# Filler matmuls on the tensor engine around the post_mix and mix1 norms

A Trainium2 kernel in raw Bass, reviewed for correctness before it was run.

## The reference

~~~python
import math
import jax, jax.numpy as jnp
from jax import lax
import numpy as np
D_MODEL = 1024
BATCH = 1
SEQ = 512
DEPTH = 1
PLE_DIM = 256
MIX_WIDTH = D_MODEL
ATTN_WIDTH = MIX_WIDTH // 2
SGU_WIDTH = MIX_WIDTH - ATTN_WIDTH
HEAD_DIM = 64
N_ATTN_HEADS = ATTN_WIDTH // HEAD_DIM
N_SGU_GROUPS = 4
SGU_GROUP_DIM = SGU_WIDTH // N_SGU_GROUPS
SGU_CHUNK = 128
DILATION_PAIRS = ((128, 1), (512, 4), (2048, 16))
QBLK = 128
D_FF = ((8 * D_MODEL + 3 * 256 - 1) // (3 * 256)) * 256
PROJ_COLS = 3 * ATTN_WIDTH + 2 * SGU_WIDTH
EPS = 1e-6
NEG = -1e30
def rmsnorm(x, g):
    xf = x.astype(jnp.float32)
    y = xf * lax.rsqrt(jnp.mean(xf * xf, axis=-1, keepdims=True) + EPS)
    return (y * g.astype(jnp.float32)).astype(x.dtype)
def layernorm(x, g, b):
    xf = x.astype(jnp.float32)
    mu = jnp.mean(xf, axis=-1, keepdims=True)
    xc = xf - mu
    y = xc * lax.rsqrt(jnp.mean(xc * xc, axis=-1, keepdims=True) + EPS)
    return (y * g.astype(jnp.float32) + b.astype(jnp.float32)).astype(x.dtype)
def dilated_branch(q, k, v, slopes, window, dilation):
    B, H, S, hd = q.shape
    span = dilation * QBLK
    s_pad = -(-S // span) * span
    M = s_pad // dilation
    nb = M // QBLK
    n_steps = window // dilation
    pad = ((0, 0), (0, 0), (0, s_pad - S), (0, 0))
    def to_blocks(t):
        t = jnp.pad(t, pad).reshape(B, H, M, dilation, hd).transpose(0, 1, 3, 2, 4)
        return t.reshape(B, H, dilation, nb, QBLK, hd)
    def with_prev(t):
        prev = jnp.pad(t, ((0, 0), (0, 0), (0, 0), (1, 0), (0, 0), (0, 0)))[:, :, :, :-1]
        return jnp.concatenate([prev, t], axis=-2)
    qb = to_blocks(q)
    kc = with_prev(to_blocks(k))
    vc = with_prev(to_blocks(v))
    s = jnp.einsum('bhrnqc,bhrnkc->bhrnqk', qb, kc)
    qi = jnp.arange(QBLK)[:, None]
    ki = jnp.arange(2 * QBLK)[None, :]
    steps = QBLK + qi - ki
    blk = jnp.arange(nb)[:, None, None]
    valid = (steps >= 0) & (steps <= n_steps) & (blk * QBLK - QBLK + ki >= 0)
    dist = (jnp.clip(steps, 0, None) * dilation).astype(jnp.float32)
    bias = -slopes[:, None, None] * dist[None]
    s = s + bias[None, :, None, None]
    s = jnp.where(valid[None, None, None], s, NEG)
    mx = jnp.max(s, axis=-1, keepdims=True)
    e = jnp.exp(s - mx)
    den = jnp.sum(e, axis=-1)
    o = jnp.einsum('bhrnqk,bhrnkc->bhrnqc', e, vc) / den[..., None]
    lse = mx[..., 0] + jnp.log(den)
    o = o.reshape(B, H, dilation, M, hd).transpose(0, 1, 3, 2, 4).reshape(B, H, s_pad, hd)[:, :, :S]
    lse = lse.reshape(B, H, dilation, M).transpose(0, 1, 3, 2).reshape(B, H, s_pad)[:, :, :S]
    return o, lse
def dilated_attention(q, k, v):
    B, S, _ = q.shape
    dtype = q.dtype
    def heads(t):
        return t.reshape(B, S, N_ATTN_HEADS, HEAD_DIM).transpose(0, 2, 1, 3).astype(jnp.float32)
    qh = heads(q) * (HEAD_DIM ** -0.5)
    kh, vh = heads(k), heads(v)
    slopes = 2.0 ** (-8.0 * (jnp.arange(N_ATTN_HEADS, dtype=jnp.float32) + 1.0) / N_ATTN_HEADS)
    outs, lses = [], []
    for window, dilation in DILATION_PAIRS:
        o, l = dilated_branch(qh, kh, vh, slopes, window, dilation)
        outs.append(o)
        lses.append(l)
    w = jax.nn.softmax(jnp.stack(lses, axis=0), axis=0)
    out = jnp.sum(w[..., None] * jnp.stack(outs, axis=0), axis=0)
    return out.transpose(0, 2, 1, 3).reshape(B, S, ATTN_WIDTH).astype(dtype)
def spatial_gating(u, z, ln_g, ln_b, w_s, b_s):
    B, S, _ = u.shape
    nc = S // SGU_CHUNK
    u = jax.nn.gelu(u).reshape(B, S, N_SGU_GROUPS, SGU_GROUP_DIM)
    z = jax.nn.gelu(z).reshape(B, S, N_SGU_GROUPS, SGU_GROUP_DIM)
    z = layernorm(z, ln_g, ln_b)
    zc = z.reshape(B, nc, SGU_CHUNK, N_SGU_GROUPS, SGU_GROUP_DIM)
    causal = jnp.tril(jnp.ones((SGU_CHUNK, SGU_CHUNK), dtype=w_s.dtype))
    wm = w_s * causal[None]
    mixed = jnp.einsum('gij,bnjgc->bnigc', wm, zc) + b_s.T[None, None, :, :, None]
    out = u * mixed.reshape(B, S, N_SGU_GROUPS, SGU_GROUP_DIM)
    return out.reshape(B, S, SGU_WIDTH)
def first_inputs(seed: int = 0) -> dict:
    key = jax.random.key(seed)
    ks = jax.random.split(key, 20)
    f32 = jnp.float32
    def nrm(k, shape, scale):
        return jax.random.normal(k, shape, f32) * scale
    def gain(k, shape):
        return 1.0 + 0.05 * jax.random.normal(k, shape, f32)
    L = DEPTH
    return {
        "x": jax.random.normal(ks[0], (BATCH, SEQ, D_MODEL), f32),
        "p": jax.random.normal(ks[1], (DEPTH, BATCH, SEQ, PLE_DIM), f32),
        "ln_pre_mix": gain(ks[2], (L, D_MODEL)),
        "w_in": nrm(ks[3], (L, D_MODEL, PROJ_COLS), D_MODEL ** -0.5),
        "sgu_ln_g": gain(ks[4], (L, SGU_GROUP_DIM)),
        "sgu_ln_b": nrm(ks[5], (L, SGU_GROUP_DIM), 0.02),
        "w_spatial": nrm(ks[6], (L, N_SGU_GROUPS, SGU_CHUNK, SGU_CHUNK), SGU_CHUNK ** -0.5),
        "b_spatial": gain(ks[7], (L, N_SGU_GROUPS, SGU_CHUNK)),
        "attn_out_norm": gain(ks[8], (L, ATTN_WIDTH)),
        "sgu_out_norm": gain(ks[9], (L, SGU_WIDTH)),
        "w_out": nrm(ks[10], (L, MIX_WIDTH, D_MODEL), MIX_WIDTH ** -0.5),
        "ln_post_mix": gain(ks[11], (L, D_MODEL)),
        "ln_pre_ffn": gain(ks[12], (L, D_MODEL)),
        "w_gate_up": nrm(ks[13], (L, D_MODEL, 2 * D_FF), D_MODEL ** -0.5),
        "w_down": nrm(ks[14], (L, D_FF, D_MODEL), D_FF ** -0.5),
        "ln_post_ffn": gain(ks[15], (L, D_MODEL)),
        "w_pe_gate": nrm(ks[16], (L, D_MODEL, D_MODEL), D_MODEL ** -0.5),
        "b_pe_gate": nrm(ks[17], (L, D_MODEL), 0.02),
        "w_pe_proj": nrm(ks[18], (L, PLE_DIM, D_MODEL), PLE_DIM ** -0.5),
    }
def first_block(x, p, ln_pre_mix, w_in, sgu_ln_g, sgu_ln_b, w_spatial, b_spatial,
              attn_out_norm, sgu_out_norm, w_out, ln_post_mix, ln_pre_ffn, w_gate_up,
              w_down, ln_post_ffn, w_pe_gate, b_pe_gate, w_pe_proj):
    h = x
    splits = [ATTN_WIDTH, 2 * ATTN_WIDTH, 3 * ATTN_WIDTH, 3 * ATTN_WIDTH + SGU_WIDTH]
    for i in range(DEPTH):
        a = rmsnorm(h, ln_pre_mix[i])
        proj = a @ w_in[i]
        q, k, v, u, z = jnp.split(proj, splits, axis=-1)
        attn = dilated_attention(q, k, v)
        sgu = spatial_gating(u, z, sgu_ln_g[i], sgu_ln_b[i], w_spatial[i], b_spatial[i])
        groups = jnp.concatenate([rmsnorm(attn, attn_out_norm[i]),
                                  rmsnorm(sgu, sgu_out_norm[i])], axis=-1)
        mixed = groups @ w_out[i]
        h = h + rmsnorm(mixed, ln_post_mix[i])
        f = rmsnorm(h, ln_pre_ffn[i])
        g, up = jnp.split(f @ w_gate_up[i], 2, axis=-1)
        y = (jax.nn.silu(g) * up) @ w_down[i]
        h = h + rmsnorm(y, ln_post_ffn[i])
        gate = jax.nn.sigmoid(h @ w_pe_gate[i] + b_pe_gate[i])
        h = h + gate * (p[i] @ w_pe_proj[i])
    return h
DEPTH_2 = 2
N_MIXERS = 2
N_A_LAYERS = (DEPTH_2 + 1) // 2
N_B_LAYERS = DEPTH_2 // 2
Q_BLOCK = 128
SB_HEADS = 16
SB_HEAD_DIM = D_MODEL // SB_HEADS
DSA_HEADS = 16
DSA_LATENT = 128
DSA_V_DIM = D_MODEL // DSA_HEADS
IDX_HEADS = 8
IDX_DIM = 64
TOPK_MAX = 256
DSA_IN = DSA_HEADS * DSA_LATENT + DSA_LATENT + IDX_HEADS * IDX_DIM + IDX_DIM + IDX_HEADS
NUM_BUCKETS = 32
MAX_DISTANCE = 128
FFN_DIM = 2816
CONV_W = 3
RMS_EPS = 1e-6
NEG_2 = -1e30
def rms_norm(x, g):
    xf = x.astype(jnp.float32)
    y = xf * lax.rsqrt(jnp.mean(xf * xf, axis=-1, keepdims=True) + RMS_EPS)
    return (y * g.astype(jnp.float32)).astype(x.dtype)
def _blocks(a):
    B, S = a.shape[0], a.shape[1]
    a = a.reshape((B, S // Q_BLOCK, Q_BLOCK) + a.shape[2:])
    return jnp.moveaxis(a, 1, 0)
def _unblocks(a):
    a = jnp.moveaxis(a, 0, 1)
    return a.reshape((a.shape[0], a.shape[1] * a.shape[2]) + a.shape[3:])
def t5_bucket(dist):
    n = jnp.maximum(dist, 0)
    max_exact = NUM_BUCKETS // 2
    nf = jnp.maximum(n, 1).astype(jnp.float32)
    large = max_exact + (jnp.log(nf / max_exact) / math.log(MAX_DISTANCE / max_exact)
                         * (NUM_BUCKETS - max_exact)).astype(jnp.int32)
    large = jnp.minimum(large, NUM_BUCKETS - 1)
    return jnp.where(n < max_exact, n, large)
def stick_breaking_attention(h, w_in, w_out):
    B, S, _ = h.shape
    qkv = h @ w_in
    q, k, v = jnp.split(qkv, 3, axis=-1)
    q = q.reshape(B, S, SB_HEADS, SB_HEAD_DIM).astype(jnp.float32) * (SB_HEAD_DIM ** -0.5)
    k = k.reshape(B, S, SB_HEADS, SB_HEAD_DIM).astype(jnp.float32)
    v = v.reshape(B, S, SB_HEADS, SB_HEAD_DIM).astype(jnp.float32)
    key_pos = jnp.arange(S)
    def block(args):
        qb, t0 = args
        t = t0 + jnp.arange(Q_BLOCK)
        z = jnp.einsum('bqhd,bshd->bhqs', qb, k)
        strict = key_pos[None, :] < t[:, None]
        log_keep = jnp.where(strict, jax.nn.log_sigmoid(-z), 0.0)
        suffix = lax.cumsum(log_keep, axis=3, reverse=True) - log_keep
        a = jnp.where(strict, jnp.exp(jax.nn.log_sigmoid(z) + suffix), 0.0)
        return jnp.einsum('bhqs,bshd->bqhd', a, v)
    starts = jnp.arange(S // Q_BLOCK) * Q_BLOCK
    o = _unblocks(lax.map(block, (_blocks(q), starts)))
    return o.reshape(B, S, SB_HEADS * SB_HEAD_DIM).astype(h.dtype) @ w_out
def dsa_attention(h, w_in, q_gain, k_gain, w_uv, w_out, rel_bias):
    B, S, _ = h.shape
    topk = min(TOPK_MAX, S // 4)
    proj = h @ w_in
    o1 = DSA_HEADS * DSA_LATENT
    o2 = o1 + DSA_LATENT
    o3 = o2 + IDX_HEADS * IDX_DIM
    o4 = o3 + IDX_DIM
    q, lat, qi, ki, wi = jnp.split(proj, [o1, o2, o3, o4], axis=-1)
    q = rms_norm(q.reshape(B, S, DSA_HEADS, DSA_LATENT), q_gain).astype(jnp.float32)
    k = rms_norm(lat, k_gain).astype(jnp.float32)
    vals = lat.astype(jnp.float32)
    qi = qi.reshape(B, S, IDX_HEADS, IDX_DIM).astype(jnp.float32)
    ki = ki.astype(jnp.float32)
    wi = wi.astype(jnp.float32) * (IDX_HEADS ** -0.5)
    bidx = jnp.arange(B)[:, None, None]
    key_pos = jnp.arange(S)
    scale = DSA_LATENT ** -0.5
    def block(args):
        qb, qib, wib, t0 = args
        t = t0 + jnp.arange(Q_BLOCK)
        isc = jax.nn.relu(jnp.einsum('bqhd,bsd->bqhs', qib, ki))
        isc = jnp.einsum('bqhs,bqh->bqs', isc, wib)
        causal = key_pos[None, :] <= t[:, None]
        isc = jnp.where(causal[None], isc, NEG_2)
        _, sel = lax.top_k(isc, topk)
        valid = sel <= t[None, :, None]
        kg = k[bidx, sel]
        vg = vals[bidx, sel]
        logits = jnp.einsum('bqhd,bqkd->bqhk', qb, kg) * scale
        bias = rel_bias[t5_bucket(t[None, :, None] - sel)]
        logits = logits + jnp.swapaxes(bias, -1, -2).astype(jnp.float32)
        logits = jnp.where(valid[:, :, None, :], logits, NEG_2)
        p = jax.nn.softmax(logits, axis=-1)
        return jnp.einsum('bqhk,bqkd->bqhd', p, vg)
    starts = jnp.arange(S // Q_BLOCK) * Q_BLOCK
    o_lat = _unblocks(lax.map(block, (_blocks(q), _blocks(qi), _blocks(wi), starts)))
    o = jnp.einsum('bshl,hlv->bshv', o_lat, w_uv.astype(jnp.float32))
    return o.reshape(B, S, DSA_HEADS * DSA_V_DIM).astype(h.dtype) @ w_out
def conv_ffn(h, w_up, conv_w, conv_b, w_down):
    S = h.shape[1]
    u = h @ w_up
    up = jnp.pad(u, ((0, 0), (CONV_W - 1, 0), (0, 0)))
    y = conv_b
    for j in range(CONV_W):
        y = y + up[:, j:j + S] * conv_w[j]
    gate, val = jnp.split(y, 2, axis=-1)
    return (jax.nn.silu(gate) * val) @ w_down
def second_inputs(seed: int = 0) -> dict:
    key = jax.random.key(seed)
    ks = jax.random.split(key, 20)
    f32 = jnp.float32
    D = D_MODEL
    def nrm(k, shape, s):
        return jax.random.normal(k, shape, f32) * s
    return {
        'x': nrm(ks[0], (BATCH, SEQ, D), 1.0),
        'c': nrm(ks[1], (BATCH, D), 1.0),
        'ada_w': nrm(ks[2], (DEPTH_2, D, 6 * D), 0.5 * D ** -0.5),
        'ada_b': nrm(ks[3], (DEPTH_2, 6 * D), 0.01),
        'norm_mix': 1.0 + nrm(ks[4], (DEPTH_2, D), 0.05),
        'norm_ffn': 1.0 + nrm(ks[5], (DEPTH_2, D), 0.05),
        'sb_w_in': nrm(ks[6], (N_A_LAYERS, D, 3 * SB_HEADS * SB_HEAD_DIM), D ** -0.5),
        'sb_w_out': nrm(ks[7], (N_A_LAYERS, SB_HEADS * SB_HEAD_DIM, D), (SB_HEADS * SB_HEAD_DIM) ** -0.5),
        'dsa_w_in': nrm(ks[8], (N_B_LAYERS, D, DSA_IN), D ** -0.5),
        'dsa_q_norm': 1.0 + nrm(ks[9], (N_B_LAYERS, DSA_LATENT), 0.05),
        'dsa_k_norm': 1.0 + nrm(ks[10], (N_B_LAYERS, DSA_LATENT), 0.05),
        'dsa_w_uv': nrm(ks[11], (N_B_LAYERS, DSA_HEADS, DSA_LATENT, DSA_V_DIM), DSA_LATENT ** -0.5),
        'dsa_w_out': nrm(ks[12], (N_B_LAYERS, DSA_HEADS * DSA_V_DIM, D), (DSA_HEADS * DSA_V_DIM) ** -0.5),
        'rel_bias': nrm(ks[13], (NUM_BUCKETS, DSA_HEADS), 0.5),
        'ffn_w_up': nrm(ks[14], (DEPTH_2, D, 2 * FFN_DIM), D ** -0.5),
        'ffn_conv_w': nrm(ks[15], (DEPTH_2, CONV_W, 2 * FFN_DIM), CONV_W ** -0.5),
        'ffn_conv_b': nrm(ks[16], (DEPTH_2, 2 * FFN_DIM), 0.01),
        'ffn_w_down': nrm(ks[17], (DEPTH_2, FFN_DIM, D), FFN_DIM ** -0.5),
    }
def second_block(x, c, ada_w, ada_b, norm_mix, norm_ffn, sb_w_in, sb_w_out, dsa_w_in,
              dsa_q_norm, dsa_k_norm, dsa_w_uv, dsa_w_out, rel_bias, ffn_w_up,
              ffn_conv_w, ffn_conv_b, ffn_w_down):
    cond = jax.nn.silu(c)
    for i in range(DEPTH_2):
        mod = cond @ ada_w[i] + ada_b[i]
        sh1, sc1, g1, sh2, sc2, g2 = [m[:, None, :] for m in jnp.split(mod, 6, axis=-1)]
        h = rms_norm(x, norm_mix[i]) * (1.0 + sc1) + sh1
        j = i // N_MIXERS
        if i % N_MIXERS == 0:
            mix = stick_breaking_attention(h, sb_w_in[j], sb_w_out[j])
        else:
            mix = dsa_attention(h, dsa_w_in[j], dsa_q_norm[j], dsa_k_norm[j],
                                dsa_w_uv[j], dsa_w_out[j], rel_bias)
        x = x + g1 * mix
        h = rms_norm(x, norm_ffn[i]) * (1.0 + sc2) + sh2
        x = x + g2 * conv_ffn(h, ffn_w_up[i], ffn_conv_w[i], ffn_conv_b[i], ffn_w_down[i])
    return x
def setup_inputs(seed=0):
    out = dict(first_inputs(seed))
    for name, value in second_inputs(seed + 1).items():
        if name != "x":
            out[name + "_2"] = value
    return out
def reference(
    x, p, ln_pre_mix, w_in, sgu_ln_g, sgu_ln_b, w_spatial, b_spatial, attn_out_norm,
    sgu_out_norm, w_out, ln_post_mix, ln_pre_ffn, w_gate_up, w_down, ln_post_ffn, w_pe_gate,
    b_pe_gate, w_pe_proj, c_2, ada_w_2, ada_b_2, norm_mix_2, norm_ffn_2, sb_w_in_2, sb_w_out_2,
    dsa_w_in_2, dsa_q_norm_2, dsa_k_norm_2, dsa_w_uv_2, dsa_w_out_2, rel_bias_2, ffn_w_up_2,
    ffn_conv_w_2, ffn_conv_b_2, ffn_w_down_2,
):
    x = first_block(
        x, p, ln_pre_mix, w_in, sgu_ln_g, sgu_ln_b, w_spatial, b_spatial, attn_out_norm,
        sgu_out_norm, w_out, ln_post_mix, ln_pre_ffn, w_gate_up, w_down, ln_post_ffn, w_pe_gate,
        b_pe_gate, w_pe_proj,
    )
    return second_block(
        x, c_2, ada_w_2, ada_b_2, norm_mix_2, norm_ffn_2, sb_w_in_2, sb_w_out_2, dsa_w_in_2,
        dsa_q_norm_2, dsa_k_norm_2, dsa_w_uv_2, dsa_w_out_2, rel_bias_2, ffn_w_up_2,
        ffn_conv_w_2, ffn_conv_b_2, ffn_w_down_2,
    )
_drawn_inputs = setup_inputs
def setup_inputs(seed=0):
    import zlib
    import numpy as np
    out = dict(_drawn_inputs(seed))
    spreads = {}
    factors = {'sgu_ln_g': 3.478,
     'sgu_ln_b': 6.822,
     'b_pe_gate': 8.0,
     'ada_b_2': 6.372,
     'norm_mix_2': 6.356,
     'norm_ffn_2': 4.896,
     'dsa_q_norm_2': 8.0,
     'dsa_k_norm_2': 8.0,
     'rel_bias_2': 5.067,
     'ffn_conv_b_2': 8.0}
    for name, (base, spread) in spreads.items():
        noise = np.random.default_rng([zlib.crc32(name.encode()), seed]).standard_normal(out[name].shape)
        drawn = base * np.exp(spread * noise) if base else spread * noise
        out[name] = __import__('jax').numpy.asarray(drawn.astype(out[name].dtype))
    for name, factor in factors.items():
        out[name] = (out[name] * factor).astype(out[name].dtype)
    return out
~~~

## The kernel before

This version passed the check below.

Parts that the change does not touch are left out, as marked.

~~~python
from contextlib import ExitStack
import math
import numpy as np
import concourse.bass as bass
from concourse import mybir
F32 = mybir.dt.float32
F32R = mybir.dt.float32r
BF16 = mybir.dt.bfloat16
U32 = mybir.dt.uint32
ACT = mybir.ActivationFunctionType
ALU = mybir.AluOpType
P = 128
S = 512
D = 1024
DC = D // P
TT = S // P
ATT = 512
A_HEADS, A_HD = 8, 64
GROUPS = 4
FF = 2816
FC = FF // P
PLE = 256
B_HEADS, B_HD = 16, 64
D_HEADS, D_LAT, D_V = 16, 128, 64
IDX_HEADS, IDX_DIM = 8, 64
TOPK = 128
BUCKETS, MAX_DIST = 32, 128
EPS = 1e-6
NEG = -1e30
TAKEN = -3e38
BLOCK = D
RAW = 4
SPLIT = 4
X_PARTS = 4
MOD = 6 * DC
SPAN = 640
ADA_STEP = 12
ADA_TURN = 12
ADA_LAST = (range(72, 75), range(75, 78))
AHEAD = 2
PHASES = [("z", 4), ("u", 4), ("q", 4), ("k", 4), ("v", 4), ("out1", 8), ("gu1", 2 * FC), ("down1", FC),
# ... lines 42 to 48 left out
N_BLOCKS = _n
COUNT = dict(PHASES)
TILES = [("z", "act", 4), ("u", "dve", 4), ("q", "dve", 4), ("k", "dve", 4), ("v", "act", 2), ("v_late", "dve", 2), ("out1", "act", 8),
# ... lines 52 to 59 left out
TOKENS_AT = {"z": 0, "bv": 3}
SPLITS = [("pre_mix", 8), ("sgu", 4), ("attn", 4), ("pre_ffn", 8), ("down1", FC), ("p", 2), ("pe_gate", 8), ("mix0", 16),
          ("battn", 8), ("ffn0", 16), ("down2", FC), ("mix1", 8), ("dattn", 8), ("ffn1", 16), ("down3", FC)]
POOL_HIGHS = {"battn": (1, 3, 5)}
SPLIT_AT, _n = {}, 0
# ... lines 65 to 67 left out
POOL_LOWS = {"battn": (1, 3, 5), "mix1": (1, 3, 5, 7)}
# ... lines 69 to 76 left out
NORM_GROUPS = {"pre_mix": (8,), "sgu": (4,), "attn": (4,), "post_mix": (7, 1), "pre_ffn": (8,),
               "post_ffn": (6, 1, 1), "mix0": (7, 1), "ffn0": (7, 1), "mix1": (6, 1, 1), "ffn1": (7, 1)}
NORM_CHUNKS = {name: sum(groups) for name, groups in NORM_GROUPS.items()}
HALVED = ("mix0", "ffn0", "ffn1")
HALF = S // 2
HALF_PIECES = 4 + 2 * 4
EARLY_SHARED = 2
GATES_SHARED = 3
# ... lines 85 to 97 left out
X_AT = {"post_mix": 0, "post_ffn": 5, "pe_gate": 13, "out2": 25, "down2": 37, "out3": 45, "down3": 57}
X_POOL = (1, 3, 5)
T_AT = {"sgu": 0, "attn": 4, "mix0": 8, "ffn0": 24, "mix1": 40, "ffn1": 48}
HALF_AT = {"pe_gate": 0, "out2": 4, "out3": 8}
VECS = [("ln_pre_mix", 8), ("attn_out_norm", 4), ("sgu_out_norm", 4), ("ln_post_mix", 8), ("ln_pre_ffn", 8),
# ... lines 103 to 108 left out
N_VECS = _n
CONSTS = ["ident", "ones", "upper", "causal", "strict"]
def two_blocks(nc, x_in, p_in, vecs_in, stream_in, ada_in, consts_in, bias_in, onehot_in, rel_in,
               sgu_g_in, sgu_b_in, bs_in, ws_in, c_in, scratch, out):
    ctx = ExitStack()
    def sb(name, shape, dt=F32, stack=None):
        return (stack or ctx).enter_context(nc.sbuf_tensor(name, shape, dt))
    def sem(name):
        return ctx.enter_context(nc.semaphore(name))
    with ctx:
# ... lines 119 to 139 left out
        ident_b = sb("ident_b", [P, P], BF16)
        strict_b = sb("strict_b", [P, P], BF16)
        mods = sb("mods", [P, 2 * MOD])
        gains = sb("gains", [P, 4, DC])
# ... lines 144 to 170 left out
        two_banks = [ctx.enter_context(nc.psum_tensor(f"bank{i}", [P, 2, S], F32)) for i in range(0, 8, 2)]
# ... lines 172 to 202 left out
        gain_landed, first_kept, first_spread, gated = sem("gain_landed"), sem("first_kept"), sem("first_spread"), sem("gated")
        zeroed, half_high, half_ready = sem("zeroed"), sem("half_high"), sem("half_ready")
        sq_ready, sq_added, group_used = sem("sq_ready"), sem("sq_added"), sem("group_used")
        rms_ready, inverse_step, rstd_ready = sem("rms_ready"), sem("inverse_step"), sem("rstd_ready")
        scaled_ready, hi_ready, lo_ready, lo_pool_ready = sem("scaled_ready"), sem("hi_ready"), sem("lo_ready"), sem("lo_pool_ready")
        x_ready, x_pool_ready = sem("x_ready"), sem("x_pool_ready")
        rstd_kept, hidden_made = sem("rstd_kept"), sem("hidden_made")
        z_step, z_std, z_normed = sem("z_step"), sem("z_std"), sem("z_normed")
        ws_masked = sem("ws_masked")
        mixed_ready, mixed_step, sgu_ready = sem("mixed_ready"), sem("mixed_step"), sem("sgu_ready")
        post_step = sem("post_step")
        silu_ready, conv_base, conv_step, hidden_ready = sem("silu_ready"), sem("conv_base"), sem("conv_step"), sem("hidden_ready")
        cond_ready, ada_done, ada_copied, mods_ready = sem("cond_ready"), sem("ada_done"), sem("ada_copied"), sem("mods_ready")
        ada_landed = [sem(f"ada_landed{j}") for j in range(4)]
        pe_ready, gate_ready, gate_step = sem("pe_ready"), sem("gate_ready"), sem("gate_step")
        index_init = sem("index_init")
        rel_row, rel_copied, rel_stored, tables_landed = sem("rel_row"), sem("rel_copied"), sem("rel_stored"), sem("tables_landed")
        out_stored = sem("out_stored")
        half_done = sem("half_done")
        wi_rows, wi_ready, wi_taken = sem("wi_rows"), sem("wi_ready"), sem("wi_taken")
        tokens_done = sem("tokens_done")
        relu_ready, index_ready, index_added = sem("relu_ready"), sem("index_ready"), sem("index_added")
        lat_squared, lat_summed, qrms_ready = sem("lat_squared"), sem("lat_summed"), sem("qrms_ready")
        dq_done, q_squared, q_summed, q_scaled, q_scaled_late, q_turned, q_placed, q_placed_late = (
            sem(n) for n in ("dq_done", "q_squared", "q_summed", "q_scaled", "q_scaled_late", "q_turned", "q_placed", "q_placed_late"))
        k_rstd_ready, k_scaled = sem("k_rstd_ready"), sem("k_scaled")
        lat_split, uv_ready, selected, top_step = sem("lat_split"), sem("uv_ready"), sem("selected"), sem("top_step")
        def freed(name, n):
            eng, before = FREED[name]
            if name == "pe_gate" and n <= 0:
                return banks_free["act"], 4 + before["act"] + n
            if eng == "x":
                return x_ready, X_AT[name] + n
            return banks_free[eng], 4 + before[eng] + n
        def x_done(name, c):
            if name == "post_mix":
                return (x_pool_ready, X_POOL.index(c) + 1) if c in X_POOL else (x_ready, 1 + sum(k not in X_POOL for k in range(c)))
            return x_ready, X_AT[name] + c + 1
        def high_done(name, c):
            mine = POOL_HIGHS.get(name, ())
            if c in mine:
                return low_done(name, c)
            return hi_ready, SPLIT_AT[name] + sum(k not in mine for k in range(c)) + 1
        def low_done(name, c):
            mine = POOL_LOWS.get(name, ())
            if c in mine:
                return lo_pool_ready, POOL_AT[name] + mine.index(c) + 1
            return lo_ready, LOW_AT[name] + sum(k not in mine for k in range(c)) + 1
        def pe_begin(pe, name):
            before = FREED[name][1]
            pe.wait_ge(banks_free["act"], 4 + before["act"])
            pe.wait_ge(banks_free["dve"], 4 + before["dve"])
        def pe_three_passes(pe, o, lhs_hi, lhs_lo, rhs_hi, rhs_lo, start, stop, **kw):
            pe.matmul(o, lhs_hi, rhs_hi, start=start, stop=False, **kw)
            pe.matmul(o, lhs_hi, rhs_lo, start=False, stop=False, **kw)
            return pe.matmul(o, lhs_lo, rhs_hi, start=False, stop=stop, **kw)
        HOLDS = 90
        def pe_tile(pe, name, j, i, first_bank=0, norm=None):
            s = (START[name] + j) % SPLIT
            pe.wait_ge(split_ready, START[name] + 1 + i)
            counter, value = freed(name, i - 3)
            pe.wait_ge(counter, value)
            if name == "k" and j == 3:
                pe.wait_ge(mixed_step, 3)
            for k in range(DC):
                if norm and k == DC - 2:
                    pe_sum_group(pe, norm, 0)
                m = pe_three_passes(pe, bank[(j + first_bank) % 4][:], w_hi[:, s, k * P:(k + 1) * P], w_lo[:, s, k * P:(k + 1) * P],
                                    a_hi[:, k, :], a_lo[:, k, :], k == 0, k == DC - 1)
            m.then_inc(block_done, 1)
        def pe_tile_pair(pe, name, j, chunks, high, low, start=True, stop=True, after=None):
            tiles = [(bank[j + n], (START[name] + j + n) % SPLIT) for n in range(2)]
            for n in range(2):
                pe.wait_ge(split_ready, START[name] + 1 + j + n)
                pe.wait_ge(*freed(name, j + n - 3))
            for k in chunks:
                cols = slice(k * P, (k + 1) * P)
                pe.wait_ge(*high(k))
                for o, s in tiles:
                    pe.matmul(o[:], w_hi[:, s, cols], a_hi[:, k, :], start=start and k == chunks[0], stop=False, skip_group_check=True)
                    pe.matmul(o[:], w_lo[:, s, cols], a_hi[:, k, :], start=False, stop=False, skip_group_check=True)
                pe.wait_ge(*low(k))
                for o, s in tiles:
                    last = stop and k == chunks[-1]
                    m = pe.matmul(o[:], w_hi[:, s, cols], a_lo[:, k, :], start=False, stop=last, skip_group_check=True)
                    if last:
                        m.then_inc(block_done, 1)
                if after is not None:
                    after(k)
        def pe_first_gates(pe, name, norm):
            tiles = [(bank[j], (START[name] + j) % SPLIT) for j in range(4)]
            def products(those, chunks):
                for k in chunks:
                    cols = slice(k * P, (k + 1) * P)
                    pe.wait_ge(hi_ready, SPLIT_AT[norm] + k + 1)
                    for o, s in those:
                        pe.matmul(o[:], w_hi[:, s, cols], a_hi[:, k, :], start=k == 0, stop=False, skip_group_check=True)
                        pe.matmul(o[:], w_lo[:, s, cols], a_hi[:, k, :], start=False, stop=False, skip_group_check=True)
                    pe.wait_ge(*low_done(norm, k))
                    for o, s in those:
                        m = pe.matmul(o[:], w_hi[:, s, cols], a_lo[:, k, :], start=False, stop=k == DC - 1, skip_group_check=True)
                        if k == DC - 1:
                            m.then_inc(block_done, 1)
            pe.wait_ge(split_ready, START[name] + 4)
            products(tiles, range(GATES_SHARED))
            products(tiles[:2], range(GATES_SHARED, DC))
            products(tiles[2:], range(GATES_SHARED, DC - 2))
            pe_sum_group(pe, norm, 0)
            products(tiles[2:], range(DC - 2, DC))
            pe_spread(pe, norm)
        def tokens_of(h):
            return slice(HALF * h, HALF * h + HALF)
        def piece(p):
            if p < 4:
                return p, slice(0, S)
# ... lines 318 to 320 left out
        def pe_sum_half(pe, name, h):
# ... lines 322 to 324 left out
            for t in (2 * h, 2 * h + 1):
                m = pe.matmul(sum_columns(name)[:, t:t + 1], square_sum[:, GROUP_AT[name] % 2, t * P:(t + 1) * P], ones[:, 0:1],
                              start=t == 2 * h, stop=True, skip_group_check=True)
            m.then_inc(group_used, 1)
        def pe_spread_half(pe, name, h):
# ... lines 330 to 333 left out
        def pe_late_halves(pe, name, norm, summed=4):
            for h in range(2):
                for c in range(4, DC):
# ... lines 337 to 341 left out
                    for k in range(DC):
                        m = pe_three_passes(pe, late_tile(c, h), w_hi[:, s, k * P:(k + 1) * P], w_lo[:, s, k * P:(k + 1) * P],
                                            a_hi[:, k, tokens_of(h)], a_lo[:, k, tokens_of(h)], k == 0, k == DC - 1, skip_group_check=True)
                    m.then_inc(block_done if h else half_done, 1)
                    if h and c == summed:
# ... lines 347 to 349 left out
        def pe_early_halves(pe, name, norm, update):
            pe_begin(pe, name)
            pe.wait_ge(x_ready, X_AT[update] + 8)
            def products(h, tiles, chunks):
                sets = [(j, bank[j][:, tokens_of(h)], (START[name] + j) % SPLIT) for j in tiles]
                for k in chunks:
                    cols = slice(k * P, (k + 1) * P)
                    pe.wait_ge(hi_ready, SPLIT_AT[norm] + DC * h + k + 1)
                    for _, o, s in sets:
                        pe.matmul(o, w_hi[:, s, cols], a_hi[:, k, tokens_of(h)], start=k == 0, stop=False, skip_group_check=True)
                        pe.matmul(o, w_lo[:, s, cols], a_hi[:, k, tokens_of(h)], start=False, stop=False, skip_group_check=True)
                    pe.wait_ge(lo_ready, LOW_AT[norm] + DC * h + k + 1)
                    for _, o, s in sets:
                        m = pe.matmul(o, w_hi[:, s, cols], a_lo[:, k, tokens_of(h)], start=False, stop=k == DC - 1, skip_group_check=True)
                        if h and k == DC - 1:
                            m.then_inc(block_done, 1)
# ... lines 366 to 376 left out
        def pe_tiles(pe, name, split=None, norm=None, done=0, end=None):
# ... lines 378 to 381 left out
            if split == "attn":
                for j in (0, 2):
                    pe_tile_pair(pe, name, j, range(4, 8), lambda k: (hi_ready, SPLIT_AT["sgu"] + k - 3), lambda k: low_done("sgu", k - 4), stop=False,
                                 after=lambda k: j == 2 and k == 5 and pe_spread(pe, "attn"))
                    if j == 0:
                        pe_sum_group(pe, "attn", 0)
                for j in (0, 2):
                    pe_tile_pair(pe, name, j, range(4), lambda k: (hi_ready, SPLIT_AT["attn"] + k + 1), lambda k: low_done("attn", k), start=False)
# ... lines 390 to 441 left out
        def pe_token_tiles(pe, name, halves=1, split=None, between=None, first_half=0):
            if name != "v" and not first_half:
                pe_begin(pe, name)
            for h in range(first_half, halves):
                for b in range(4):
# ... lines 447 to 470 left out
                    if name == "z" and b == 2:
                        pe.wait_ge(consts_landed, 16)
                        pe_sum_group(pe, "pre_mix", 0)
        def sum_columns(name):
            if name in HALVED:
                return rstd_bank[:, HALF:HALF + TT]
            return (bank[0] if name in ("post_ffn", "mix1") else bank[4])[:, 0:TT]
        def pe_sum_group(pe, name, g):
            size, before = NORM_GROUPS[name][g], sum(NORM_GROUPS[name][:g])
            if size > 1:
# ... lines 481 to 483 left out
            for t in range(TT):
                m = pe.matmul(sum_columns(name)[:, t:t + 1], square_sum[:, (GROUP_AT[name] + g) % 2, t * P:(t + 1) * P], ones[:, 0:1],
                              start=g == t == 0, stop=g == len(NORM_GROUPS[name]) - 1, skip_group_check=True)
            m.then_inc(group_used, 1)
        def pe_spread_rows(pe):
            for t in range(TT):
                m = pe.transpose(rstd_bank[:, t * P:(t + 1) * P], rms[:, 1, t:t + 1].broadcast_to([P, P]), ident)
            return m
        def pe_spread(pe, name):
            pe.wait_ge(inverse_step, 5 * inverse_index(name) + 5)
            pe_spread_rows(pe).then_inc(rstd_ready, 1)
        def pe_norm(pe, name, first=0):
            for g in range(first, len(NORM_GROUPS[name])):
                pe_sum_group(pe, name, g)
            pe_spread(pe, name)
        def pe_down(pe, name, n, norm=None):
            def chunk(j, i, start=False):
# ... lines 501 to 504 left out
                for c in (4, 5, 6, 7, 0, 1, 2, 3) if start else range(DC):
                    if start and c == 0:
                        pe_begin(pe, {"down1": "pe_proj", "down2": "qi", "down3": "end"}[name])
                    m = pe_three_passes(pe, bank[c][:], w_hi[:, s, c * P:(c + 1) * P], w_lo[:, s, c * P:(c + 1) * P],
                                        hi, lo, start, False, skip_group_check=True)
                    if c == (3 if start else DC - 1):
                        m.then_inc(block_done, 1)
# ... lines 512 to 520 left out
            for c in range(DC):
                for i in last:
                    s, j = (START[name] + i) % SPLIT, i % 4
                    m = pe_three_passes(pe, bank[c][:], w_hi[:, s, c * P:(c + 1) * P], w_lo[:, s, c * P:(c + 1) * P],
                                        a_hi[:, j, :], a_lo[:, j, :], False, i == FC - 1, skip_group_check=True)
                    if c == DC - 1:
                        m.then_inc(block_done, 1)
                if c < DC - 1:
                    m.then_inc(down_done, 1)
                if norm and c == DC - 1:
                    pe_sum_group(pe, norm, 0)
        def attention(name, heads):
            sems = {k: sem(f"{name}_{k}") for k in
# ... lines 534 to 556 left out
        A_FIRST, A_TURNED = 3 * TT, 4
        A_BANKS, A_TURN, A_NORM = (0, 1, 2, 4), 4, 2
        A_FIRST_BANKS = (4, 6, 5, 7, 4, 6, 5, 7, 4, 6, 5, 7)
        A_SCORED_AT = (2, 5, 6, 8, 10, 12)
        A_GATING = (A_FIRST + 3, A_FIRST + 5, A_FIRST + 7, A_FIRST + 9)
        A_CATCH_UP = ([4], [5], [6, 7], [8], [9, 10], [11], [12, 13], [14], [15, 16], [17])
# ... lines 563 to 596 left out
        def pe_first_units(pe, p):
            if p == 3:
                pe_spread(pe, "sgu")
            if p in A_SCORED_AT:
                first = 2 * A_SCORED_AT.index(p)
# ... lines 602 to 739 left out
        D_STEPS = [(c, i) for c in range(D_HEADS // 2) for i in range(TT)]
        D_TURN, D_OUT = 2, 4
        D_NORM, D_COPY, D_EVACUATE = 1, 3, 5
# ... lines 743 to 756 left out
        def pe_attention(pe):
            n = len(D_STEPS)
            for step in range(n + D_OUT):
                if step < n:
# ... lines 761 to 767 left out
                    for side in range(2):
                        pe.matmul(d_place(step)[:, side, :], big[:, 2 * c + side, i * P:(i + 1) * P], k_lat[:, 0:cols],
                                  start=True, stop=True, skip_group_check=True).then_inc(d_scores, 1)
                q = step - D_OUT
                if q >= 0:
# ... lines 773 to 842 left out
        B_PAIRS, B_UNITS = B_HEADS // 2, 5
        B_DENSE, B_WEIGHTS = (0, 1), 8
        B_EARLY = 6
# ... lines 846 to 865 left out
        def pe_stick(pe):
            def logits(c, side, j, first):
# ... lines 868 to 870 left out
                pe.matmul(o[:, at:at + S - P * j], big[rows, c, i * P:(i + 1) * P], big[rows, 16 + c, 0:S - P * j],
                          start=first, stop=True, skip_group_check=True)
            def mask(side, j):
                o, at = b_bank(side, j)
                own = at + P * (TT - 1 - j)
                return pe.matmul(o[:, own:own + P], strict_b[:], ident_b[:], start=False, stop=True, skip_group_check=True)
            def logits_of_early_queries(c):
                pe.wait_ge(*freed("bqk", 2 * c + 2))
# ... lines 879 to 941 left out
        def pe_early(pe, j, chunks):
            pe.wait_ge(split_ready, START["out2"] + 1 + j)
            s = (START["out2"] + j) % SPLIT
            for k in chunks:
                cols = slice(k * P, (k + 1) * P)
                last = k == DC - 1
                pe.wait_ge(*high_done("battn", k))
                pe.matmul(bank[j][:], w_hi[:, s, cols], a_hi[:, k, :], start=k == 0, stop=False, skip_group_check=True)
                pe.matmul(bank[j][:], w_lo[:, s, cols], a_hi[:, k, :], start=False, stop=False, skip_group_check=True)
                pe.wait_ge(*low_done("battn", k))
                m = pe.matmul(bank[j][:], w_hi[:, s, cols], a_lo[:, k, :], start=False, stop=last, skip_group_check=True)
                if last:
                    m.then_inc(block_done, 1)
# ... lines 955 to 1068 left out
        INVERSE_LAT = NORM_INDEX["mix1"] + 1
        INVERSE_Q = INVERSE_LAT + 1
# ... lines 1071 to 1284 left out
        def _(pool):
# ... lines 1286 to 1291 left out
                pool.wait_ge(high_ready, b + 1)
                pool.tensor_tensor(w_lo[:, s, :], raw[:, j, :], f32(w_hi[:, s, :]), ALU.subtract).then_inc(split_ready, 1)
            def pool_lows(name):
                for c in range(1, DC, 2):
                    write_low(pool, lo_pool_ready, name, c)
            def split_stream(first, end):
                turns = (end - first) // RAW
                if turns:
                    with pool.Fori(0, turns) as r:
                        for j in range(first, first + RAW):
                            split(j % RAW, j % SPLIT, r * RAW + j, r + j // RAW)
                for b in range(first + turns * RAW, end):
                    split(b % RAW, b % SPLIT, b, b // RAW)
            pool.wait_ge(raw_landed[0], 16)
            pool.sem_inc(split_begun, 1)
            for n, (high, low) in enumerate(((half_high, half_ready), (high_ready, split_ready))):
                part = slice(n * S, (n + 1) * S)
                pool.tensor_scalar(w_hi[:, 0, part], raw[:, 0, part], 1.0, 1.0, ALU.mult, ALU.mult).then_inc(high, 1)
                pool.wait_ge(high, 1)
                pool.tensor_tensor(w_lo[:, 0, part], raw[:, 0, part], f32(w_hi[:, 0, part]), ALU.subtract).then_inc(low, 1)
            for b in range(1, SPLIT):
                split(b, b, b, 0, wait=False)
            split_stream(SPLIT, START["gu1"] + SPLIT)
            for c in range(DC):
                if c in X_POOL:
                    add_post(pool, 0, c, x_pool_ready)
                if c >= 2:
                    add_square(pool, "pre_ffn", c - 1)
            add_square(pool, "pre_ffn", DC - 1)
            split_stream(START["gu1"] + SPLIT, START["out2"] + SPLIT)
            for k in POOL_LOWS["battn"]:
                halves_of_early(pool, k)
            split_stream(START["out2"] + SPLIT, START["qi"] + AHEAD)
            pool_lows("mix1")
            begun = START["qi"] + AHEAD
            for g in range(3):
                ahead = START["dq"] + (11, 15, 17)[g]
                split_stream(begun, ahead)
                begun = ahead
                pool.wait_ge(inverse_step, 5 * (INVERSE_Q + g) + 5)
                for t in range(TT):
                    scale_queries(pool, g, t).then_inc(q_scaled, 1)
            split_stream(begun, START["out3"] + 3)
            pool.wait_ge(q_scaled_late, TT)
            pool.wait_ge(tables_landed, 32)
            pool.wait_ge(selected, TT)
            for n, (h, i) in enumerate(masked_units):
                cols = P * (i + 1)
                if n >= 4:
                    pool.wait_ge(d_masked, d_units.index(masked_units[n - 4]) + 1)
                pool.tensor_tensor(table_buf(n)[:, 0:cols], d_table(h, cols), not_selected[:, i, 0:cols], ALU.add).then_inc(table_ready, 1)
                if n == 3:
                    split_stream(START["out3"] + 3, START["out3"] + 4)
            split_stream(START["out3"] + 4, N_BLOCKS)
        @block.tensor
        def _(pe):
            pe.wait_ge(zeroed, 1)
            for _ in range(HOLDS):
                pe.matmul(bank[5][:, 0:P], strict_b[:], strict_b[:], start=True, stop=True, skip_group_check=True)
            pe_token_tiles(pe, "z", split="pre_mix")
            pe_spread(pe, "pre_mix")
            pe.wait_ge(masks_ready, 1)
            pe.wait_ge(onehot_landed, 32)
            big_flat = big[:].rearrange("p c s -> p (c s)")
            for n in range(2):
                m = pe.matmul(bank[6 + n][0:D_HEADS, 0:SPAN // 2], big_flat[0:BUCKETS + 1, 20 * S + SPAN:20 * S + SPAN + D_HEADS],
                              big_flat[0:BUCKETS + 1, 20 * S + n * (SPAN // 2):20 * S + (n + 1) * (SPAN // 2)], start=True, stop=True)
            m.then_inc(rel_row, 1)
            pe_tiles(pe, "u")
            pe_tiles(pe, "q")
            pe.wait_ge(z_normed, 2 * 16 + TT)
            pe.wait_ge(ws_masked, 1)
            for g in range(GROUPS):
                if g == 2:
                    pe.wait_ge(*freed("q", 4))
                if g == 3:
                    pe.wait_ge(mixed_step, 1)
                for i in range(TT):
                    m = pe.matmul(bank[(4, 5, 3, 4)[g]][:, i * P:(i + 1) * P], big[:, 16 + i, g * P:(g + 1) * P], ws[:, g, :],
                                  start=True, stop=True)
                m.then_inc(mixed_ready, 1)
            pe_tiles(pe, "k")
            pe.wait_ge(masks_ready, 3)
            pe.wait_ge(mixed_step, 4)
            pe_sum_group(pe, "sgu", 0)
            pe_token_tiles(pe, "v", between=pe_first_units)
            pe_pairs(pe)
            pe_tiles(pe, "out1", "attn", norm="post_mix")
            pe_norm(pe, "post_mix", 1)
            pe_tiles(pe, "gu1", "pre_ffn")
            pe_down(pe, "down1", 0, norm="post_ffn")
            for g in range(1, 3):
                pe_sum_group(pe, "post_ffn", g)
            pe.wait_ge(down_taken, 8)
            pe.wait_ge(inverse_step, 5 * NORM_INDEX["post_ffn"] + 1)
            pe_begin(pe, "pe_proj")
            pe.wait_ge(*low_done("p", 1))
            for b in range(2):
                s = (START["pe_proj"] + b) % SPLIT
                pe.wait_ge(split_ready, START["pe_proj"] + b + 1)
                for t in range(4):
                    pe.wait_ge(*freed("pe_proj", 4 * b + t - 3))
                    for k in range(2):
                        o = (2 * t + k) * P
                        m = pe_three_passes(pe, bank[t][:], w_hi[:, s, o:o + P], w_lo[:, s, o:o + P],
                                            a_hi[:, 6 + k, :], a_lo[:, 6 + k, :], k == 0, k == 1)
                    m.then_inc(*((pe_ready, 1) if t < 3 else (block_done, 1)))
                    if b == 0 and t == 1:
                        pe_spread(pe, "post_ffn")
            pe_tiles(pe, "pe_gate", "pe_gate", end=4)
            pe_late_halves(pe, "pe_gate", "mix0", summed=5)
            pe_first_values(pe)
            pe_token_tiles(pe, "bv", 2, first_half=1)
            pe_stick(pe)
            pe_tiles(pe, "out2", "battn", end=4)
            pe_late_halves(pe, "out2", "ffn0")
            pe_early_halves(pe, "gu2", "ffn0", "out2")
            pe_tiles(pe, "gu2", done=4)
            pe_down(pe, "down2", 1, norm="mix1")
            pe_norm(pe, "mix1", 1)
            pe_tiles(pe, "qi", "mix1")
            pe_tiles(pe, "ki")
            INDEX_PLACES = [(1, 0), (1, 1), (1, 2), (1, 3), (2, 0), (2, 1), (2, 2), (2, 3), (3, 0), (5, 1), (5, 2), (5, 3)]
            def index_scores(first):
                if first == 0:
                    pe.wait_ge(*freed("ki", 1))
                    pe.wait_ge(index_init, 6)
                    pe.wait_ge(wi_taken, 1)
                else:
                    pe.wait_ge(relu_ready, first)
                for n in (first, first + 1):
                    i, h = 1 + n // IDX_HEADS, n % IDX_HEADS
                    cols = P * (i + 1)
                    pe.matmul(bank[(4, 6)[n % 2]][:, 0:cols], big[half(h), 16 + h // 2, i * P:(i + 1) * P],
                              tmp[half(h), 2 + h % 2, 0:cols], start=True, stop=True).then_inc(index_ready, 1)
            def dq_block(g, b):
                i = 4 * g + b
                s = (START["dq"] + i) % SPLIT
                pe.wait_ge(split_ready, START["dq"] + i + 1)
                for t in range(TT):
                    if b == 0:
                        pe.wait_ge(*(freed("dq", 4 * (g - 1) + t + 1) if g else freed("lat", t // 3)))
                    for k2 in range(2):
                        k = 2 * b + k2
                        m = pe_three_passes(pe, bank[t][:], a_hi[:, k, t * P:(t + 1) * P], a_lo[:, k, t * P:(t + 1) * P],
                                            w_hi[:, s, k2 * S:(k2 + 1) * S], w_lo[:, s, k2 * S:(k2 + 1) * S], k == 0, k == DC - 1)
                    if b == 3 and t < 3:
                        m.then_inc(dq_done, 1)
                    if t == TT - 1:
                        m.then_inc(block_done, 1)
                    if (i, t) in INDEX_PLACES:
                        index_scores(2 * INDEX_PLACES.index((i, t)))
            def turn_queries(g):
                if g == 0:
                    pe.wait_ge(relu_ready, 3 * IDX_HEADS)
                else:
                    pe.wait_ge(q_placed, 4 * g)
                for t in range(TT):
                    pe.wait_ge(*((q_scaled, 4 * g + t + 1) if g < 3 else (q_scaled_late, t + 1)))
                    for h in range(4):
                        m = pe.transpose(bank[(5, 7, 4, 6)[h]][:, t * P:(t + 1) * P], q_tokens(g, t)[:, h * P:(h + 1) * P], ident)
                        if t == TT - 1:
                            m.then_inc(q_turned, 1)
            pe.wait_ge(*freed("lat", -1))
            pe_tile(pe, "lat", 0, 0, first_bank=3)
            pe.wait_ge(wi_rows, 1)
            for t in range(TT):
                m = pe.transpose(bank[4][:, t * IDX_HEADS:(t + 1) * IDX_HEADS], index_rows[:, t * P:(t + 1) * P],
                                 ident[IDX_DIM:IDX_DIM + IDX_HEADS, IDX_DIM:IDX_DIM + IDX_HEADS])
            m.then_inc(wi_ready, 1)
            for i in range(D_HEADS):
                dq_block(i // 4, i % 4)
                if i == 0:
                    pe.wait_ge(lat_squared, 1)
                    for t in range(TT):
                        m = pe.matmul(lat_sums[:, t:t + 1], tmp[:, 0, t * P:(t + 1) * P], ones[:, 0:1],
                                      start=t == 0, stop=True, skip_group_check=True)
                    m.then_inc(lat_summed, 1)
                if i == 1:
# ... lines 1471 to 1539 left out
        def _(a):
# ... lines 1541 to 1602 left out
            act_high(a, "attn", 4)
            act_stream_squares(a, "post_mix", 4, lambda c: a.wait_ge(block_done, START["out1"] + c + 1), banks_free["act"])
            act_rms(a, "post_mix")
            for c in range(DC + 1):
                if c < DC:
                    a.wait_ge(*x_done("post_mix", c))
                    a.activation(a_hi[:, c, :], x[:, c, :], ACT.Copy, scale=vec("ln_pre_ffn", c)).then_inc(hi_ready, 1)
                if c:
# ... lines 1611 to 1672 left out
            act_split_hidden(a, "down2")
            act_x_squares(a, "mix1", "down2")
            act_rms(a, "mix1")
            act_high(a, "mix1", DC, shift=lambda c: mod(1, 0, c))
            for c in range(4):
                act_tile(a, "qi", c, START["qi"] + c, big[:, 16 + c, :])
# ... lines 1679 to 1875 left out
        def _(v):
            v.memset(strict_b[:], 0.0).then_inc(zeroed, 1)
            v.memset(big[BUCKETS:BUCKETS + 1, 21, SPAN - S:SPAN - S + D_HEADS], NEG).then_inc(masks_ready, 1)
            for c in range(DC):
# ... lines 1880 to 1911 left out
            v.tensor_copy(ident_b[:], ident).then_inc(masks_ready, 1)
            v.tensor_copy(strict_b[:], strict).then_inc(masks_ready, 1)
            v.wait_ge(z_std, 1)
            gate_tile(1)
# ... lines 1916 to 1969 left out
            dve_scale_split(v, "attn", "attn", 4, lambda c: big[:, c, :], lambda c: vec("attn_out_norm", c))
            dve_diag(v, "post_mix")
            def low_of_unscaled(c):
                v.wait_ge(hi_ready, SPLIT_AT["pre_ffn"] + c + 1)
                v.scalar_tensor_tensor(a_lo[:, c, :], x[:, c, :], vec("ln_pre_ffn", c), f32(a_hi[:, c, :]), ALU.mult,
                                       ALU.subtract).then_inc(lo_ready, 1)
            for c in range(DC):
                if c - 4 in X_POOL:
                    v.wait_ge(*x_done("post_mix", c - 4))
                v.scalar_tensor_tensor(tmp[:, c % 4, :], y[:, c, :], vec("ln_post_mix", c), rstd_bank[:], ALU.mult, ALU.mult).then_inc(post_step, 1)
                if c not in X_POOL:
# ... lines 1981 to 2055 left out
            dve_split_hidden(v, "down2")
            dve_residual(v, "down2", 0, 5, lambda c: wait_down(v, 1, c), "mix1")
            dve_diag(v, "mix1", add=False)
            dve_scale_split(v, "mix1", "mix1", DC, lambda c: x[:, c, :], lambda c: gains[:, 2, c:c + 1], lambda c: mod(1, 0, c))
            v.wait_ge(*low_done("mix1", DC - 2))
            v.wait_ge(*low_done("mix1", DC - 1))
            for i in range(1, TT):
                v.memset(big[:, 20 + i, 0:i * P], 0.0).then_inc(index_init, 1)
# ... lines 2064 to 2198 left out
def kernel(**inputs):
# ... lines 2200 to 2220 left out
    args = [nc.dram_tensor(k, v.shape, F32, kind="ExternalInput").ap() for k, v in arrays.items()]
    scratch = nc.dram_tensor("rel_rows", (D_HEADS, SPAN), F32, kind="Internal").ap()
    out = nc.dram_tensor("out", (P, DC, S), F32, kind="ExternalOutput").ap()
# ... lines 2224 to 2228 left out
~~~

## The change

The tensor engine idles while the sum of squares, the inverse root and the normalised splits of `post_mix` and `mix1` are computed elsewhere, and its clock drops after a few microseconds of idling. The change turns the start-up warming loop into a helper, `pe_holds`. It issues short bf16 matmuls of `strict_b` into a scratch corner of a PSUM bank at those waits. `pe_norm` is unrolled at the two places so that fillers fit between the group sums, the spread and the next projection. No result of a filler is read.

~~~diff
--- before.py
+++ after.py
@@ -256,8 +256,11 @@
             pe.matmul(o, lhs_hi, rhs_hi, start=start, stop=False, **kw)
             pe.matmul(o, lhs_hi, rhs_lo, start=False, stop=False, **kw)
             return pe.matmul(o, lhs_lo, rhs_hi, start=False, stop=stop, **kw)
         HOLDS = 90
+        def pe_holds(pe, n, b):
+            for _ in range(n):
+                pe.matmul(b[:, 0:P], strict_b[:], strict_b[:], start=True, stop=True, skip_group_check=True)
         def pe_tile(pe, name, j, i, first_bank=0, norm=None):
             s = (START[name] + j) % SPLIT
             pe.wait_ge(split_ready, START[name] + 1 + i)
             counter, value = freed(name, i - 3)
@@ -1345,10 +1348,9 @@
             split_stream(START["out3"] + 4, N_BLOCKS)
         @block.tensor
         def _(pe):
             pe.wait_ge(zeroed, 1)
-            for _ in range(HOLDS):
-                pe.matmul(bank[5][:, 0:P], strict_b[:], strict_b[:], start=True, stop=True, skip_group_check=True)
+            pe_holds(pe, HOLDS, bank[5])
             pe_token_tiles(pe, "z", split="pre_mix")
             pe_spread(pe, "pre_mix")
             pe.wait_ge(masks_ready, 1)
             pe.wait_ge(onehot_landed, 32)
@@ -1376,9 +1378,13 @@
             pe_sum_group(pe, "sgu", 0)
             pe_token_tiles(pe, "v", between=pe_first_units)
             pe_pairs(pe)
             pe_tiles(pe, "out1", "attn", norm="post_mix")
-            pe_norm(pe, "post_mix", 1)
+            pe_holds(pe, 10, bank[7])
+            pe_sum_group(pe, "post_mix", 1)
+            pe_holds(pe, 20, bank[7])
+            pe_spread(pe, "post_mix")
+            pe_holds(pe, 36, bank[7])
             pe_tiles(pe, "gu1", "pre_ffn")
             pe_down(pe, "down1", 0, norm="post_ffn")
             for g in range(1, 3):
                 pe_sum_group(pe, "post_ffn", g)
@@ -1407,9 +1413,14 @@
             pe_late_halves(pe, "out2", "ffn0")
             pe_early_halves(pe, "gu2", "ffn0", "out2")
             pe_tiles(pe, "gu2", done=4)
             pe_down(pe, "down2", 1, norm="mix1")
-            pe_norm(pe, "mix1", 1)
+            pe_sum_group(pe, "mix1", 1)
+            pe_holds(pe, 10, bank[7])
+            pe_sum_group(pe, "mix1", 2)
+            pe_holds(pe, 20, bank[7])
+            pe_spread(pe, "mix1")
+            pe_holds(pe, 28, bank[7])
             pe_tiles(pe, "qi", "mix1")
             pe_tiles(pe, "ki")
             INDEX_PLACES = [(1, 0), (1, 1), (1, 2), (1, 3), (2, 0), (2, 1), (2, 2), (2, 3), (3, 0), (5, 1), (5, 2), (5, 3)]
             def index_scores(first):
~~~

## The check

The check is the build for the chip, then a run in the instruction-level simulator with its race detector on. The run must end, and the outputs must be finite and agree with the reference within bounds. The ways it can end:

A. it passes
B. a data race: two accesses to the same memory (SBUF, PSUM or DRAM) that nothing orders, a PSUM bank conflict among them
C. a semaphore race: a wait that different increments can meet, or an increment or clear that is not ordered with a wait and can change what the wait sees
D. deadlock or hang: instructions wait on each other for ever, whether the build finds the cycle, the simulator stops, or the run times out
E. NaN or inf turns up in an output or on the way
F. wrong values: finite, but they differ from the reference by more than the check allows
G. a read of memory that was never written or still holds another tile's data, or an access out of bounds
H. the build refuses the kernel: no space, an operand or instruction that the hardware rules do not allow, or a check of the builder such as low-precision accumulation
I. the chip stops the program with an error

## The review, before the run

**What is new.** Each hold writes `bank[7][:, 0:P]` with `start=True` and carries no wait and no increment. Semaphore counts are therefore unchanged. Unrolling `pe_norm(…, 1)` keeps the same calls: group 1 and the spread for `post_mix` (7, 1), and groups 1, 2 and the spread for `mix1` (6, 1, 1). The operands are legal: bf16 on both sides, 128 columns, fp32 PSUM. The start-up holds are the same instructions as before, on `bank[5]`.

**`strict_b`.** The memset precedes `zeroed`. The later copy is covered by `pe.wait_ge(masks_ready, 3)`, which the tensor engine passes before `v`. The shown code writes nothing into it after that.

**post_mix, bank 7.** `out1` runs on banks 0 to 3: `bank[j + n]` for the pairs and `% 4` in `pe_tile`. Its sums go to `bank[4]`. `rstd_bank` cannot be bank 7, because the `rel_row` matmuls write banks 6 and 7 directly after `pe_spread(pe, "pre_mix")` with no wait on readers. The attention phase used bank 7 earlier. Its results must have passed through the `attn` norm, on which the engine waits before finishing `out1`. Then `gu1` uses banks 0 to 3 and `down1` writes bank 7 from the same engine. This looks safe, though the attention evacuations are not all shown.

**mix1, bank 7.** The situation differs here, because `pe_down` accumulates eight output chunks in all eight banks: `bank[c][:]` for `c in range(DC)`. Bank 7 holds chunk 7 of `down2`. Its consumer is the vector engine in `dve_residual(v, "down2", 0, 5, lambda c: wait_down(v, 1, c), "mix1")`, which adds the gated bank contents to `x`. Nothing copies the bank out first.

The tensor engine's waits before the first filler run as follows:
- `pe_sum_group(pe, "mix1", 0)`, at the end of `pe_down`, needs squares 0 to 5 added.
- `pe_sum_group(pe, "mix1", 1)` has size 1 and needs the square of chunk 6.
- That square needs `x_done("down2", 6)`, which is `x_ready` ≥ 37 + 6 + 1 = 44.
- The vector engine posts 45 only after it has read bank 7 for chunk 7.

Then comes `pe_holds(pe, 10, bank[7])`, with no wait for 45. Only the following `pe_sum_group(pe, "mix1", 2)` depends on chunk 7's square and so on the finished read. The first ten fillers are one group too early; the 20 and 28 later ones are ordered.

In time the two probably meet. The scalar engine squares chunk 6 in about 0.6 µs while the vector engine adds an earlier square and then reads bank 7 for about 0.65 µs. A filler landing there replaces the first 128 tokens of chunk 7 with a product of masks. It is also a tensor write against a vector read in one bank and quadrant, which the Trainium skill's PSUM page lists as a collision that the hardware does not arbitrate.

One thing could save it: the vector engine might add square 5 only after its chunk-7 residual. Group 0's wait would then order the read before the fillers. That loop is not shown. A lag of one chunk, as the pool engine does with `add_square(pool, "pre_ffn", c - 1)`, puts square 5 before chunk 7 and gives no such order.

**Other points.** Sum columns for `mix1` are in bank 0, so the holds' `start=True` in bank 7 does not clear the written-bits of that open group. `qi` uses banks 0 to 3. Later tensor writes to bank 7, such as `turn_queries`, follow in program order. No new wait exists, so a deadlock is unlikely.

Least trusted: `pe_holds(pe, 10, bank[7])` between groups 1 and 2 of `mix1`. Wrong values would follow as well, but the race detector should speak first.

Chances: A 11%, B 80%, C 1%, D 1%, E 1%, F 4%, G 1%, H 1%, I 0%.

Forecast: B

## The result

The version failed with a data race.

~~~text
PsumBankConflict: PSUM bank conflict (core 0): PE WRITE(bank6) and the earlier DVE READ(bank6) both use PSUM bank 7, partitions 0-31, and nothing orders them: the earlier instruction is DVE instruction #1040 and engine PE is only synchronized with DVE instructions through #1039. Two engines may not access one 2048-byte PSUM bank within the same 32-partition quadrant at the same time, reads included and whether or not their bytes overlap (here partitions 0-127 on DVE and 0-127 on PE): the bank is one single-ported RAM per partition and the hardware does not arbitrate. On trn2 the NEFF runs to completion and NRT reports TRAINIUM_NC_ERROR_TYPE_PSUM_COLLISION (NRT_EXEC_COMPLETED_WITH_ERR, code 1004), a colliding read can return corrupted data and a colliding Activation or DVE write is mostly dropped; measured for every pairing of a PE write, an Activation read or write and a DVE read or write in one block, clean across quadrants and across banks. Order the two with a semaphore wait, or put them on different banks. (neuron-cc's scheduler fences such pairs, in a pass concourse does not run; Tile serializes the accesses to each PSUM bank.)
Prior Instruction I-11211 : DVE TensorScalarPtr wait:S[block_done]>=202 out=[dt.float32@x_set+3584:[[4096, 128], [1, 512]]] in=[dt.float32@bank6_set+512:[[1024, 128], [1, 512]], dt.float32@mods_set+47:[[96, 128], [1, 1]], dt.float32@x_set+3584:[[4096, 128], [1, 512]]] op0=AluOpType.mult reverse0=False op1=AluOpType.add reverse1=False apply_transpose=False is_tensor_scalar_addr=False is_scalar_tensor_tensor=True is_tensor_tensor_scan=False negate_second_output=False  update:S[x_ready]++1
Current Instruction I-5131 :  PE Matmult out=[dt.float32@bank6_set+512:[[1024, 128], [1, 128]]] in=[dt.bfloat16@strict_b_set:[[128, 128], [1, 128]], dt.bfloat16@strict_b_set:[[128, 128], [1, 128]]] start_tensor_calc=True stop_tensor_calc=True tile_size=(128, 128) tile_position=(0, 0) 
~~~

## The repair

A later version passed the same check. Against the failing version:

~~~diff
--- before.py
+++ after.py
@@ -1409,23 +1409,23 @@
             pe_first_values(pe)
             pe_token_tiles(pe, "bv", 2, first_half=1)
             pe_stick(pe)
             pe_tiles(pe, "out2", "battn", end=4)
             pe_late_halves(pe, "out2", "ffn0")
             pe_early_halves(pe, "gu2", "ffn0", "out2")
             pe_tiles(pe, "gu2", done=4)
             pe_down(pe, "down2", 1, norm="mix1")
             pe_sum_group(pe, "mix1", 1)
-            pe_holds(pe, 10, bank[7])
+            pe_holds(pe, 10, bank[4])
             pe_sum_group(pe, "mix1", 2)
-            pe_holds(pe, 20, bank[7])
+            pe_holds(pe, 20, bank[4])
             pe_spread(pe, "mix1")
-            pe_holds(pe, 28, bank[7])
+            pe_holds(pe, 28, bank[4])
             pe_tiles(pe, "qi", "mix1")
             pe_tiles(pe, "ki")
             INDEX_PLACES = [(1, 0), (1, 1), (1, 2), (1, 3), (2, 0), (2, 1), (2, 2), (2, 3), (3, 0), (5, 1), (5, 2), (5, 3)]
             def index_scores(first):
                 if first == 0:
                     pe.wait_ge(*freed("ki", 1))
                     pe.wait_ge(index_init, 6)
                     pe.wait_ge(wi_taken, 1)
                 else:
~~~

## Why

**The instruction in the message.** The DVE instruction #1040 reads `bank6_set+512`. The banks are allocated in pairs of `[P, 2, S]`, so element 512 of the pair that starts at bank 6 is the start of bank 7. It writes `x_set+3584`, and 3584 = 7 × 512, so this is chunk 7 of `x`. Its scalar is `mods_set+47`, and 47 = 5 × 8 + 7. That fits `dve_residual(v, "down2", 0, 5, lambda c: wait_down(v, 1, c), "mix1")` at its last chunk: the gated output of `down2` is added to `x` straight out of PSUM.

The PE instruction writes 128 columns of the same bank, with `strict_b_set` as both inputs. It is a filler from `pe_holds`.

**Why nothing orders them.** `pe_down` accumulates chunk `c` in `bank[c][:]`, so bank 7 holds live data until the residual has read it.

After the last product of `down2`, the tensor engine sums group 0 of `mix1` inside `pe_down` and then group 1. The groups are (6, 1, 1), so these cover chunks 0 to 6. Chunk 6's square needs `x_ready` at 37 + 6 + 1 = 44. The read of bank 7 posts 45.

The message agrees: PE "is only synchronized with DVE instructions through #1039", and the read is #1040. `pe_holds(pe, 10, bank[7])` comes next and carries no wait, so it may write while the vector engine still reads, or before.

The message does not say which batch the filler belongs to. The batch of ten is the one that fits, because the batches of 20 and 28 follow `pe_sum_group(pe, "mix1", 2)`, whose input is chunk 7's square. The wait lines inside `pe_sum_group` are left out, so the ordering of those two batches is inferred.

**The repair.** It moves the three `mix1` batches of fillers to `bank[4]`. That bank held chunk 4, which the vector engine reads before chunks 5 and 6. Group 1's wait depends on chunk 6, so the read of bank 4 is finished before the first filler. The order comes from waits and not from timing, so this is a cure.

The new bank brings no clash that the code shows. The `mix1` sum columns are in `bank[0]`, so a filler's `start=True` in bank 4 does not clear their written-bits. `qi` runs on banks 0 to 3. Later tensor writes to bank 4, such as the `wi` transposes, follow in program order.

By the same reasoning only the change to the batch of ten is needed. The lines for 20 and 28 keep the three batches on one bank. A version that moves the first line alone, or drops it, was not run.

**What has nothing to do with it.** The helper itself, the start-up holds on `bank[5]` and the three `post_mix` batches on `bank[7]` stay as they were in the version that passes. For `post_mix` bank 4 would be wrong, since its open sums are in columns 0 to 3 of `bank[4]` and a filler there would overwrite them.

**Not settled.** The first error stops the run, so it does not show whether the output would also have been wrong.

## On a chip

Yes, it can do harm on a chip. The Trainium skill's PSUM page says that a TensorE write and a VectorE read in one bank and quadrant are not arbitrated, that the run ends with status 1004, and that colliding reads mostly return wrong data. By the code, a filler that lands before the read would also replace the first 128 tokens of chunk 7; how often either happens depends on timing that nothing shown measures.

## The review in hindsight

The review was right in letter and place. The step that decided it was to treat bank 7 separately at each of the two sites, and to ask at `mix1` which `x_ready` value the tensor engine had already waited for: 44 for chunk 6, against 45 for the read of bank 7. The message says the same with instruction numbers, #1039 against #1040.

It also correctly cleared the batches of 20 and 28, as far as the left-out waits allow, and the `post_mix` fillers on bank 7, which the passing version keeps.

It left one escape open: "the vector engine might add square 5 only after its chunk-7 residual". The message closes it, since group 0's wait would then have carried PE past #1040. The printed code does not show that loop, so holding this open was fair.

## What to carry to other kernels

When filler or warming matmuls are put into a wait, find what their target bank last held and who reads it. Then check that the tensor engine has already waited for that last read, and not for an earlier step of the same loop. Where an accumulation fills all eight banks and another engine drains them in order, an early-drained bank can be covered by a wait that does not cover the last one. Check as well that no open accumulation group sits in the bank chosen, because `start=True` clears the written-bits of the whole bank in every 32-partition quadrant that the filler writes.
